# A change to a kernel

A Trainium2 kernel in raw Bass. Each change is traced through the code before it is run; then its result is given, and at the end why.

## The inputs

From the reference program:

~~~python
D_MODEL = 2048
BATCH = 1
SEQ = 256
DEPTH = 2
N_A_LAYERS = DEPTH // 2
N_B_LAYERS = DEPTH - N_A_LAYERS
SSM_WIDTH = D_MODEL // 2
SSM_GROUP = 16
SSM_GROUPS = SSM_WIDTH // SSM_GROUP
SSM_STATE = 64
DT_MIN = 0.001
DT_MAX = 0.1
N_HEADS = 16
HEAD_DIM = 128
N_KV_HEADS = 4
HEADS_PER_KV = N_HEADS // N_KV_HEADS
ATTN_WIDTH = N_HEADS * HEAD_DIM
KV_WIDTH = N_KV_HEADS * HEAD_DIM
N_BRANCH = 3
CMP_BLOCK = 32
CMP_STRIDE = 16
SEL_BLOCK = 64
N_SELECT = 16
WINDOW = 512
Q_BLOCK = 64
B_IN_WIDTH = ATTN_WIDTH * (1 + N_BRANCH) + N_BRANCH * N_HEADS
LN_EPS = 1e-5
DEEPNORM_ALPHA = (2 * DEPTH) ** 0.25
DEEPNORM_BETA = (8 * DEPTH) ** -0.25
MASK_VALUE = -1e30
FORCE_SCORE = 1e6
DEPTH_2 = 1
DIFF_WIDTH = D_MODEL // 2
SB_WIDTH = D_MODEL - DIFF_WIDTH
DIFF_QK_DIM = 64
DIFF_V_DIM = 2 * DIFF_QK_DIM
DIFF_HEADS = DIFF_WIDTH // DIFF_V_DIM
SB_HEAD_DIM = 128
SB_HEADS = SB_WIDTH // SB_HEAD_DIM
D_FF = 4 * D_MODEL
ROPE_THETA = 500000.0
ROPE_FRACTION_DEN = 4
BLOCK_Q = 128
def setup_inputs(seed=0):
    out = dict(first_inputs(seed))
    for name, value in second_inputs(seed + 1).items():
        if name != "x":
            out[name + "_2"] = value
    return out
def setup_inputs(seed=0):
    import zlib
    import numpy as np
    out = dict(_drawn_inputs(seed))
    spreads = {}
    factors = {'a_lam_re': 64.0,
     'a_b_re': 3.596,
     'a_b_im': 3.661,
     'a_c_re': 3.674,
     'a_c_im': 3.496,
     'a_b_glu': 38.178,
     'cmp_pos_k': 61.542,
     'cmp_pos_v': 8.0,
     'lambda_q1_2': 8.0,
     'lambda_k1_2': 8.0}
    for name, (base, spread) in spreads.items():
        noise = np.random.default_rng([zlib.crc32(name.encode()), seed]).standard_normal(out[name].shape)
        drawn = base * np.exp(spread * noise) if base else spread * noise
        out[name] = jnp.asarray(drawn.astype(out[name].dtype))
    for name, factor in factors.items():
        out[name] = (out[name] * factor).astype(out[name].dtype)
    return out
~~~

## The kernel

This version passes the check below. Parts that the changes do not touch are left out, as marked.

~~~python
import math
import numpy as np
import concourse.bass as bass
from concourse import mybir
F32 = mybir.dt.float32
F32R = mybir.dt.float32r
ALU = mybir.AluOpType
ACT = mybir.ActivationFunctionType
AX_X = mybir.AxisListType.X
P = 128
TOK = 256
NT = TOK // P
DM = 2048
KT = DM // P
COLS = 512
SLOTS = 8
SPLIT = 4
# ... lines 18 to 21 left out
PH, NB = 4, TOK // 4
QST = NST // 4
HEADS, KVH, HD = 16, 4, 128
NCMP, CSTRIDE, CBLOCK = 15, 16, 32
# ... lines 26 to 40 left out
U_AIN, U_GLU, U_AOUT, U_KV, U_NSA = 0, 4, 5, 7, 14
U_BOUT, U_QKV, U_WOUT, U_MLP = 30, 34, 46, 50
G_AIN, G_GLU, G_AOUT, G_KV, G_NSA = 0, 4, 6, 10, 16
# ... lines 44 to 53 left out
class Steps:
    def __init__(self, eng, sem):
        self.eng, self.sem, self.base, self.n = eng, sem, 0, 0
    def inc(self, ins):
        ins.then_inc(self.sem, 1)
        self.n += 1
        return self.base + self.n
    def wait(self, value=None):
        self.eng.wait_ge(self.sem, self.base + self.n if value is None else value)
    def link(self, ins):
        self.inc(ins)
        self.wait()
_CONST = {}
# ... lines 67 to 73 left out
def constants():
    c = np.zeros((P, CONST_W), np.float32)
    def put(name, value):
        at, width = _CONST[name]
# ... lines 78 to 88 left out
    pos = np.arange(TOK, dtype=np.float32)
# ... lines 90 to 102 left out
    valid = (n * CSTRIDE + CBLOCK - 1 <= t) & (n < NCMP)
# ... lines 104 to 107 left out
def build(nc, ins, out):
    from contextlib import ExitStack
    ctx = ExitStack()
    base = 16640
    top = [base]
    def at(name, shape, dt, offset):
        return nc.alloc_sbuf_tensor_at(name, shape, dt, offset=offset)
    def sem(name):
        return ctx.enter_context(nc.semaphore(name))
    K1 = 1024
# ... lines 118 to 123 stand in the diff
    HH = at("h_high", [P, KT, TOK], F32R, base + 112 * K1)
    HL = at("h_low", [P, KT, TOK], F32R, base + 128 * K1)
    placed = {}
    def region(start, limit):
        place = [start]
        def take(name, shape, dt=F32):
            size = int(np.prod(shape[1:])) * 4
            t = at(name, shape, dt, base + place[0])
            placed[name] = base + place[0]
# ... lines 133 to 136 left out
    END = 207 * K1 + 500
    small = region(144 * K1, 157 * K1)
    CST = small("constants", [P, CONST_W])
    PR = small("param_rows", [P, 2, P])
    PT = small("param_cols", [P, 2, P])
    TMP = small("transposed_tmp", [P, 2, 2, TOK])
    def const(name):
        a, w = _CONST[name]
        return CST[:, a:a + w]
    ID = const("ident")
# ... lines 147 to 159 left out
    YT = ssm("y_cols", [P, CB, TOK])
# ... lines 161 to 173 left out
    BBC = at("b_powers_compact", [P, 2, QST, PH, 16], F32, placed["z_cols"] + 4 * K1)
    CXC = at("c_powers_compact", [P, 3, 2, QST, 16], F32, placed["z_cols"])
    BASE = at("rotation_base", [P, 2, NST, 16], F32, placed["transposed_tmp"])
    XF = [at("x_cols0", [P, KT // 2, TOK], F32, placed["u_cols"]), at("x_cols1", [P, KT // 2, TOK], F32, base + 112 * K1)]
    CX = [at(f"c_powers{i}", [P, PH, 2, QST, 2, 16], F32, base + (96 + 8 * i) * K1) for i in range(2)]
    GL = at("g_low", [P, CB, TOK], F32R, base + 96 * K1)
    core = region(112 * K1, 144 * K1)
# ... lines 181 to 184 left out
    BB = core("b_powers", [P, 2, QST, PH, 2, 16])
    CC = core("c_compact", [P, 2, NST, 16])
    kv = region(157 * K1, END)
    KS = kv("k_slc_cols", [P, KVH, TOK])
    KW = kv("k_win_cols", [P, KVH, TOK])
    VS = kv("v_slc_rows", [P, NT, COLS])
    VW = kv("v_win_rows", [P, NT, COLS])
    KC = kv("k_cmp_cols", [P, 16, KVH])
# ... lines 193 to 201 stand in the diff
    OB = nsa("branch_out", [P, 3, NT, COLS])
    ZB = nsa("z_tmp", [P, NT, COLS])
    QT = nsa("q_cols", [P, 4, TOK])
    PB_ = nsa("probs", [P, 2, 384])
    PTB = nsa("probs_cols", [P, 2, 384])
    CP = nsa("cmp_probs", [P, 2, 4, 16])
    GATE = nsa("gates", [P, NT, GATES])
    NM = nsa("neg_max", [P, 2, 8])
    RS = nsa("row_sum", [P, 2, 8])
# ... lines 211 to 213 left out
    GT = at("gate_cols", [P, TOK], F32, placed["probs"])
    GW = at("gate_w", [P, KT, GATES], F32, base + kv_end)
    GWS = [at("gate_w_high", [P, KT, GATES], F32R, base + kv_end + 3 * K1),
           at("gate_w_low", [P, KT, GATES], F32R, base + kv_end + 6 * K1)]
    HN = at("normed_rows", [P, NT, DM], F32, base + 173 * K1)
    GB2 = at("gain_bias", [P, 2, DM], F32, base + 181 * K1)
    SQR = at("row_squares_out", [P, COLS], F32, base + 203 * K1)
# ... lines 221 to 234 left out
    SM = att("head_small", [P, 2, 24])
# ... lines 236 to 244 left out
    ACC = [ctx.enter_context(nc.psum_tensor(f"acc{i}", [P, NT, COLS], F32)) for i in range(2)]
    BANKS = [ctx.enter_context(nc.psum_tensor(f"banks{i}", [P, 2, COLS], F32)) for i in range(2)]
    BK = [BANKS[i // 2][:, i % 2, :] for i in range(4)]
# ... lines 248 to 251 left out
    slot_used = sem("slot_used")
    acc_free = sem("acc_free")
    act_part = sem("act_part")
# ... lines 255 to 270 left out
    tab_dve, tab_act = sem("tab_dve"), sem("tab_act")
    zeroed = sem("zeroed")
    glu_bias = sem("glu_bias")
    ring_full, ring_read = sem("ring_full"), sem("ring_read")
    bb_ready, cx_first, cx_ready = sem("bb_ready"), sem("cx_first"), sem("cx_ready")
    bb_spread, cx_spread = sem("bb_spread"), sem("cx_spread")
    diag_ready, decay_ready = sem("diag_ready"), sem("decay_ready")
# ... lines 278 to 283 stand in the diff
    s_full, nm_ready, p_ready = sem("s_full"), sem("nm_ready"), sem("p_ready")
    t_full, pt_ready, o_full, o_read = sem("t_full"), sem("pt_ready"), sem("o_full"), sem("o_read")
    z_tanh, z_used = sem("z_tanh"), sem("z_used")
    rot_raw, rot_full = sem("rot_raw"), sem("rot_full")
    a_full, b_full, c_full = sem("a_full"), sem("b_full"), sem("c_full")
    a_dve, a_act, w_dve = sem("a_dve"), sem("a_act"), sem("w_dve")
    b_act, ss_act, ms_dve, r_pool, on_dve = sem("b_act"), sem("ss_act"), sem("ms_dve"), sem("r_pool"), sem("on_dve")
# ... lines 291 to 324 left out
    def _(sp):
        def slot(unit, s, src, view=None):
            if isinstance(unit, int) and unit == U_AIN + 1:
                sp.wait_ge(slot_used, s + 1)
# ... lines 329 to 331 left out
            sp.dma_start(dst, src).then_inc(raw_in[s], 16)
        def unit_wide(unit, w, col0, row0=0):
# ... lines 334 to 353 left out
        def u_phases(q):
            sp.wait_ge(acc_free, q // 2 + 1)
# ... lines 356 to 374 left out
        sp.wait_ge(slot_used, SLOTS * (U_GLU + 1))
        sp.dma_start(X[:, :, :], x_in).then_inc(x_loaded, 16)
        unit_half(U_AOUT + 1, A_OUT, 2 * COLS)
        for u, c in enumerate(KV_COL):
# ... lines 379 to 381 left out
            for s in range(SLOTS):
                w1 = ins["cmp_w1_k" if s < 4 else "cmp_w1_v"]
                src = w1[bass.ds(1024 * (s % 4), 1024), :].rearrange("(i d) e -> d i e", d=HD)
# ... lines 385 to 394 left out
        for n in range(12):
            half, kind = divmod(n, 6)
# ... lines 397 to 410 left out
    def _(pe):
        def tick(tau, s, mode, pair, kt, start, stop, xh, xl):
            k = s % SPLIT
            pe.wait_ge(lo_ready, tau + 1)
            for j in range(2):
                first, last = start and j == 0, stop and j == 1
                for n, (xa, wa) in enumerate(((xh, WH), (xh, WL), (xl, WH))):
# ... lines 418 to 421 left out
                    else:
                        for m in range(4):
                            ins_ = nc.tensor.matmul(ACC[pair][:, m // 2, (m % 2) * TOK:(m % 2 + 1) * TOK],
                                                    wa[:, k, j, m * P:(m + 1) * P], xa[:, kt + j, :],
                                                    start=first and n == 0 and m % 2 == 0, stop=last and n == 2,
                                                    skip_group_check=True)
            ins_.then_inc(slot_used, 1)
        def gemm(unit, group, mode, xh=XH, xl=XL, ready=None, extras=None, s0=0, s1=SLOTS, kt0=0, parity=None):
            g2 = group if parity is None else parity
            if group >= 2:
                pe.wait_ge(acc_free, group - 1)
            for s in range(s0, s1):
                if ready is not None:
                    ready(s)
                tick(unit * SLOTS + s, s, mode, g2 % 2, kt0 + 2 * (s - s0), s == s0, s == s1 - 1, xh, xl)
                if extras is not None:
                    extras(s)
        def tiles_apart(unit, pair, kt0, start, xh, xl):
            for t in range(NT):
                for s in range(SPLIT, SLOTS):
# ... lines 442 to 449 left out
                    if t:
                        ins_.then_inc(slot_used, 1)
                if t == 0:
                    ins_.then_inc(tile_full, 1)
        def tile_turn(first, n, rows=0):
# ... lines 455 to 457 left out
            pe.wait_ge(tile_rows, rows + 4 * t + b + 1)
# ... lines 459 to 461 left out
        def keep_busy(group, n):
            pe.wait_ge(acc_free, group - 1)
# ... lines 464 to 471 left out
        def transposes(first, rows, ready=None, i0=0, i1=8):
# ... lines 473 to 487 left out
        def whole_tick(s):
            pe.wait_ge(raw_in[s], 16)
            pe.wait_ge(tr_tmp, TR_X + s + 1)
            for j in range(2):
                kt = 2 * s + j
                for m in range(4):
                    ins_ = nc.tensor.matmul(ACC[0][:, m // 2, (m % 2) * TOK:(m % 2 + 1) * TOK], RAW[:, s, j, m * P:(m + 1) * P],
                                            XF[kt // 8][:, kt % 8, :], start=kt == 0 and m % 2 == 0, stop=kt == KT - 1,
                                            skip_group_check=True)
            ins_.then_inc(slot_used, 1)
        pe.wait_ge(const_in, 16)
        x_turn(0)
        def params_turn(n):
# ... lines 501 to 504 left out
            nc.tensor.transpose(ACC[1][:, n, 0:P], PR[:, 1 - n, :], ID).then_inc(params_full, 1)
# ... lines 506 to 509 left out
        def c_turn(n):
# ... lines 511 to 515 left out
            for ri in range(2):
                for cb in range(4):
                    for w in range(2):
                        pick = ID.rearrange("p (s w c) -> p s w c", w=2, c=16)[:, :, w, :]
# ... lines 520 to 522 left out
        def b_turn(q):
            pe.wait_ge(bb_spread, q + 1)
            for n in range(4):
                bank = ring(b_fill(q, n))
                for j in range(4):
                    rows = BB[:, j % 2, 2 * n + j // 2, :, :, :].rearrange("p k w c -> p (k w c)")
                    ins_ = nc.tensor.transpose(bank[:, j * P:(j + 1) * P], rows, ID)
                ins_.then_inc(ring_full, 1)
        def u_turn():
            bank = ring(u_fill())
            pe.wait_ge(acc_free, 1)
# ... lines 534 to 640 left out
        for n, (c, k) in enumerate(GLU_ORDER):
            if k == 0:
                pe.wait_ge(acc_free, G_GLU + c - 1)
# ... lines 644 to 647 left out
        for c in range(3):
            gemm(U_AOUT + c // 2, G_AOUT + c, "rows", HH, HL, s0=4 * (c % 2), s1=4 * (c % 2) + 4, kt0=CB,
                 ready=lambda s, c=c: pe.wait_ge(h_ready, 4 + s + 1) if c == 0 else None)
        pe.wait_ge(acc_free, G_AOUT + 2)
        tiles_apart(U_AOUT + 1, (G_AOUT + 3) % 2, CB, True, HH, HL)
        for n in range(6):
            if n == 4:
                keep_busy(G_KV, 7)
            tile_turn(TR_X1, n)
        keep_busy(G_KV, 4)
# ... lines 658 to 660 left out
        gemm(U_KV, G_KV, "cols", ready=tiles_ready(TR_X1), extras=later_turns)
        gemm(U_KV + 1, G_KV + 1, "cols")
        gemm(U_KV + 2, G_KV + 2, "cols")
        pe.wait_ge(comp_dve, 2)
        for kv_ in range(2):
            for s4 in range(4):
                s = 4 * kv_ + s4
# ... lines 668 to 683 stand in the diff
            ins_ = nc.tensor.matmul(BK[1][0:NCMP, h * HD:(h + 1) * HD], HC[:, 1, 0:NCMP, h], W2[:, 1, :],
                                    start=True, stop=True)
        ins_.then_inc(comp_full, 1)
# ... lines 687 to 693 stand in the diff
                                        start=kt == 0 and n == 0, stop=kt == KT - 1 and n == 2)
        ins_.then_inc(gate_full, 1)
        gemm(U_NSA, G_NSA, "cols")
        pe.wait_ge(gate_tanh, 1)
        pe.wait_ge(ln_cols_in, 32)
        nc.tensor.transpose(BK[2][:, P:P + 32], PR[0:32, 1, :], ID[0:32, 0:32])
        for t in range(NT):
            ins_ = nc.tensor.transpose(BK[2][:, t * GATES:(t + 1) * GATES], GT[0:GATES, t * P:(t + 1) * P], ID[0:GATES, 0:GATES])
        ins_.then_inc(gate_full, 1)
        def rows_turn(g):
            pe.wait_ge(rows_ready, g + 1)
            for i in range(2):
                for j in range(2):
                    for t in range(NT):
                        h = 2 * i + j
                        ins_ = nc.tensor.transpose(BK[i][:, (j * NT + t) * P:(j * NT + t + 1) * P],
                                                   YB[:, t, h * P:(h + 1) * P], ID)
                ins_.then_inc(tr_full, 1)
        def group(g, more):
            def scores(n):
                if n == 0:
                    pe.wait_ge(acc_free, g * 4 + (G_NSA + 1))
# ... lines 716 to 774 left out
        for u in range(3):
            gemm(U_BOUT + u, G_BOUT + u, "rows", HH, HL,
                 ready=(lambda s: pe.wait_ge(split_done, TR_Y + s + 1)) if u == 0 else None,
                 extras=(lambda s: rows_turn(3) if s == 2 else None) if u == 0 else None)
        pe.wait_ge(acc_free, G_BOUT + 2)
# ... lines 780 to 790 left out
                ins_ = nc.tensor.matmul(BK[3][:, t_ * P:(t_ + 1) * P], const("ones"), RD[:, t_, :], start=True, stop=True)
# ... lines 792 to 800 left out
        def diff_scores(n):
            h = n % 4
            if h == 0:
                pe.wait_ge(acc_free, G_QKV + 6 * (n // 4) + 3)
# ... lines 805 to 844 left out
        def sb_scores(n):
            h = n % 4
            if h == 0:
                pe.wait_ge(acc_free, G_QKV + 6 * (n // 4) + 6)
# ... lines 849 to 853 left out
        def sb_sums(n):
# ... lines 855 to 859 left out
            nc.tensor.matmul(BK[1][:, P:TOK], const("ones"), c[:, TOK:384], start=False, stop=True,
                             skip_group_check=True).then_inc(sb_summed, 1)
# ... lines 862 to 898 left out
        def residual_turns(chunk):
            pe.wait_ge(acc_free, G_WOUT + chunk + 1)
# ... lines 901 to 922 left out
        def wide(unit, free, pairs, ready=None, extras=None):
# ... lines 924 to 941 left out
        def quarter(q, first, last):
            g0 = q * 8 + G_MLP
            for j in range(4):
                wide(q * 8 + (U_MLP + j), (g0 - 1, g0) if j == 0 else (g0 + (j - 1), g0 + (j - 1)), (0, 1) if j % 2 == 0 else (2, 3),
                     ready=split_ready(TR_H2) if first and j == 0 else None,
                     extras=(lambda s: residual_turns(3) if s == 0 else None) if first and j == 0 else None)
# ... lines 948 to 960 left out
    def _(act):
# ... lines 962 to 972 left out
        def unit(base_=0, first=None, extras=None, ticks=SLOTS):
            for s in range(ticks):
                high(base_)
                if s == 0 and first is not None:
                    first()
                if extras is not None:
                    extras(s)
        def done(ticks, base_=0):
            act.wait_ge(slot_used, base_ + ticks)
# ... lines 982 to 986 left out
        rows = [(PR[0:32, 1, :], ins["a_lam_re"][0].rearrange("(s w) p -> s (w p)", w=2)),
# ... lines 988 to 990 left out
        for dst, src in rows:
# ... lines 992 to 1045 left out
        def b_copy(q):
            for n in range(4):
# ... lines 1048 to 1050 left out
                nc.scalar.activation(BT[:, 2 * n:2 * n + 2, :, :].rearrange("p s r n -> p (s r n)"), bank[:, :], ACT.Copy).then_inc(ring_read, 1)
        def u_turned():
            bank = filled(u_fill())
            nc.scalar.activation(UP[0][:, :, :].rearrange("p s n -> p (s n)"), bank[:, :], ACT.Copy).then_inc(ring_read, 1)
        def bu_copy(q):
            if q:
                act.wait_ge(inputs_read, q)
            for ri in range(2):
                bank = filled(bu_fill(q, ri))
                nc.scalar.activation(BU[:, ri, :, :].rearrange("p s n -> p (s n)"), bank[:, :], ACT.Copy).then_inc(ring_read, 1)
# ... lines 1061 to 1077 left out
        def decay(q):
            if q >= 2:
                act.wait_ge(scanned, q - 1)
            nc.scalar.activation(DECAY[:, q % 2, :, 1:NB], SP[:, 6, 8 * q:8 * q + 8].unsqueeze(2).to_broadcast([P, QST, NB - 1]),
                                 ACT.Copy).then_inc(decay_ready, 1)
        def u_copy(au):
# ... lines 1084 to 1089 left out
            ins_.then_inc(acc_free, 1)
        def z_epilogue(zu):
            for b in range(2):
                if b == 0:
                    done(SLOTS * (zu + 3))
                nc.scalar.activation(ZT[:, 4 * zu + 2 * b:4 * zu + 2 * b + 2, :].rearrange("p m t -> p (m t)"),
                                     ACC[zu][:, b, :], ACT.Tanh, scale=0.5).then_inc(act_part, 1)
        def gelu(q):
            act.wait_ge(y_full, q + 1)
            nc.scalar.activation(YT[:, 2 * q:2 * q + 2, :].rearrange("p m t -> p (m t)"), BK[3][:, :], ACT.Gelu_apprx_tanh).then_inc(gelu_done, 1)
        def beside(tau):
            if tau == 0:
                params_copy(1, 1)
                act.wait_ge(params_done, 1)
                nc.scalar.activation(SP[:, 0, :], PT[:, 1, 64:96], ACT.Exp).then_inc(tab_act, 1)
# ... lines 1105 to 1199 left out
        for c in range(2):
# ... lines 1201 to 1203 left out
            for m in range(4):
                bias = PT[:, 0, 72 + 4 * c + m:73 + 4 * c + m]
                if c == 0 and m == 0:
                    act.wait_ge(glu_bias, 1)
                nc.scalar.activation(ACC[c][:, m // 2, (m % 2) * TOK:(m % 2 + 1) * TOK], ACC[c][:, m // 2, (m % 2) * TOK:(m % 2 + 1) * TOK],
                                     ACT.Tanh, scale=0.5, bias=bias).then_inc(act_part, 1)
# ... lines 1210 to 1212 left out
        def tile_turned(first, m, row, gain, bias):
# ... lines 1214 to 1217 left out
            for kt in range(k0, k0 + width):
                j = kt - k0
                ins_ = nc.scalar.activation(TMP[:, m % 2, :, :].rearrange("p j t -> p (j t)")[:, j * P:(j + 1) * P],
                                            BK[k0 // 4][:, kt % 4 * P:(kt % 4 + 1) * P], ACT.Identity,
                                            scale=PT[:, row, gain + kt:gain + kt + 1], bias=PT[:, row, bias + kt:bias + kt + 1])
            ins_.then_inc(tr_tmp, 1)
        for m in range(9):
            tile_turned(TR_X1, m, 0, 0, 16)
            if m in (4, 6, 7):
                high(0)
        def half_copy(unit_, group, dst, scale=1.0):
            done(SLOTS * (unit_ + 1))
            nc.scalar.activation(dst, ACC[group % 2][:, 0, :], ACT.Copy, scale=scale).then_inc(act_part, 1)
# ... lines 1231 to 1249 stand in the diff
        act.wait_ge(gate_full, 1)
        nc.scalar.activation(GT[0:GATES, :], BK[3][0:GATES, 0:TOK], ACT.Tanh, scale=0.5).then_inc(gate_tanh, 1)
        def rows_copy(g):
            for i in range(2):
                m = g * 2 + (TR_Y + i)
                act.wait_ge(tr_full, m + 1)
                act.wait_ge(split_done, m - 1)
                nc.scalar.activation(TMP[:, i, :, :], BK[i].rearrange("p (j t) -> p j t", j=2)[:, :, :], ACT.Copy).then_inc(tr_tmp, 1)
        def group(g, more, base_):
            def probs(n):
# ... lines 1260 to 1265 left out
                for t in range(NT):
                    lo, w = (0, P) if t == 0 else (P, TOK)
                    ins_ = nc.scalar.activation(PB_[:, n % 2, lo:lo + w], BK[n % 2][:, lo:lo + w], ACT.Exp,
                                                bias=NM[:, n % 2, t:t + 1], accum_out=RS[:, n % 2, t:t + 1])
                ins_.then_inc(p_ready, 1)
            def turned_probs(n):
# ... lines 1272 to 1274 left out
                if n < 2:
                    nc.scalar.activation(PTC[0:16, n, :], BK[2][0:16, :], ACT.Copy).then_inc(pt_ready, 1)
                else:
                    nc.scalar.activation(PTB[:, n % 2, :], BK[2][:, 0:384], ACT.Copy).then_inc(pt_ready, 1)
            def z_tanh_(j):
                act.wait_ge(slot_used, g * 32 + SLOTS * (U_NSA + 2 + j))
                if j:
                    act.wait_ge(z_used, g * 3 + j)
                for t in range(NT):
                    nc.scalar.activation(ZB[:, t, :], ACC[(1 + j) % 2][:, t, :], ACT.Tanh, scale=0.5).then_inc(z_tanh, 1)
# ... lines 1285 to 1298 left out
        def q_epilogue(g):
            act.wait_ge(slot_used, g * 32 + SLOTS * (U_NSA + 5))
            nc.scalar.activation(flat(QT[:, 0:2, :]), ACC[0][:, 0, :], ACT.Copy, scale=HD ** -0.5).then_inc(act_part, 1)
        done(SLOTS * (U_NSA + 1))
        nc.scalar.activation(flat(QT[:, 0:2, :]), ACC[0][:, 0, :], ACT.Copy, scale=HD ** -0.5).then_inc(act_part, 1)
# ... lines 1304 to 1359 left out
        def second_stage(kind, j, i):
            for h in range(4):
                n = 4 * j + h
                order = 8 * j + (0 if kind == "diff" else 4) + h
                if kind == "diff":
                    if i == 4 * h:
                        for m in range(2):
# ... lines 1367 to 1370 left out
                            for t in range(NT):
                                lo, w = (0, P) if t == 0 else (P, TOK)
                                ins_ = nc.scalar.activation(dst[:, n % 2, lo:lo + w], BK[m][:, lo:lo + w], ACT.Exp,
                                                            bias=SM[:, n % 2, 2 * m + t:2 * m + t + 1],
                                                            accum_out=SM[:, n % 2, 4 + 2 * m + t:5 + 2 * m + t])
                            ins_.then_inc(a_act, 1)
                    if i == 4 * h + 2:
# ... lines 1378 to 1380 left out
                        nc.scalar.activation(PT2[:, n % 2, :], BK[2][:, 0:384], ACT.Copy).then_inc(b_act, 1)
# ... lines 1382 to 1385 left out
                else:
                    if i == 4 * h:
# ... lines 1388 to 1391 left out
                        nc.scalar.activation(a, a, ACT.Ln, bias=1.0).then_inc(sb_act, 1)
# ... lines 1393 to 1432 left out
        for ticks, chunks in ((7, (0, 1)), (8, (2,)), (4, ())):
# ... lines 1434 to 1436 left out
            for c in chunks:
                act.wait_ge(acc_free, G_WOUT + c + 1)
# ... lines 1439 to 1441 left out
        def hidden(q, j):
            act.wait_ge(slot_used, q * 64 + SLOTS * (U_MLP + j + 1))
            for b in range(2):
                if j:
                    act.wait_ge(hid_dve, q * 8 + (2 * j - 1 + b))
                nc.scalar.activation(SUM[:, b, :].rearrange("p (m t) -> p m t", m=2), halves(j, b)[:, :, 1, :], ACT.Copy).then_inc(hid_part, 1)
            for b in range(2):
                act.wait_ge(hid_dve, q * 8 + (2 * j + b + 1))
                kt = 4 * j + 2 * b
                nc.scalar.activation(flat(HH[:, kt:kt + 2, :]), HID[:, b, :], ACT.Copy).then_inc(hid_high, 1)
        def quarter(q, base_, last, extras=None):
            for j in range(8):
                ticks = SLOTS - LEAD if last and j == 7 else SLOTS
                unit(base_, first=(lambda j=j: hidden(q, j - 1)) if 1 <= j <= 4 else None, ticks=ticks,
                     extras=extras if j == 0 else None)
                if last and j >= 5:
                    act.wait_ge(acc_free, G_MLP + 24 + j)
# ... lines 1459 to 1478 left out
    def _(v):
        steps = Steps(v, dve_steps)
        seen = [SLOTS]
        V = nc.vector
# ... lines 1483 to 1490 left out
        def unit(base_=0, first=None, extras=None, ticks=SLOTS):
            for s in range(ticks):
                low(base_)
                if s == 0 and first is not None:
                    first()
                if extras is not None:
                    extras(s)
        def flat(x):
            return x.rearrange("p m t -> p (m t)")
        def f32(x):
            return x.bitcast(F32)
        parts = [0]
        def part():
            parts[0] += 1
            v.wait_ge(act_part, parts[0])
        def split(high, low_, src, sem_=None):
# ... lines 1507 to 1515 left out
        def split_turned(first, i0=0, i1=8):
# ... lines 1517 to 1659 left out
        def turn_states(q, i):
            if i == 0:
                steps.wait()
# ... lines 1663 to 1668 left out
            if i == 2:
                steps.wait()
# ... lines 1671 to 1682 left out
        def z_epilogue(zu):
            for b in range(2):
# ... lines 1685 to 1687 left out
                if b:
                    ins_.then_inc(acc_free, 1)
# ... lines 1690 to 1696 left out
        def beside(tau):
# ... lines 1698 to 1749 left out
            if tau == 13:
                v.wait_ge(params_done, 2)
                V.tensor_scalar(PT[:, 0, 72:80], PT[:, 0, 72:80], 0.5, None, ALU.mult, ALU.bypass).then_inc(glu_bias, 1)
# ... lines 1753 to 1770 left out
        steps.wait()
        for c in range(2):
            for b in range(2):
# ... lines 1774 to 1777 left out
                if b:
                    ins_.then_inc(acc_free, 1)
                    v.wait_ge(acc_free, G_GLU + c + 1)
# ... lines 1781 to 1787 left out
                src = YT[:, 4 * c + 2 * b:4 * c + 2 * b + 2, :].rearrange("p k (i n) -> p k i n", i=PH)
                hi_, lo_ = (x[:, kt:kt + 2, :].rearrange("p k (n i) -> p k i n", i=PH) for x in (HH, HL))
                split(hi_, lo_, src, h_ready)
        def residual(unit_done, pair, chunk, alpha=None):
            v.wait_ge(slot_used, unit_done)
            for t in range(NT):
# ... lines 1794 to 1800 left out
                if t:
                    ins_.then_inc(acc_free, 1)
                else:
                    steps.inc(ins_)
        def chunk_stats(chunk, group):
            v.wait_ge(acc_free, group + 1)
            for t in range(NT):
                steps.inc(V.bn_stats(STATS[:, t, chunk, :], X[:, t, chunk * COLS:(chunk + 1) * COLS]))
        def tile_residual(t, chunk, group, alpha):
            xr = X[:, t, chunk * COLS:(chunk + 1) * COLS]
            ins_ = V.scalar_tensor_tensor(xr, xr, alpha, ACC[group % 2][:, t, :], ALU.mult, ALU.add)
            if t:
                ins_.then_inc(acc_free, 1)
                v.wait_ge(acc_free, group + 1)
# ... lines 1815 to 1818 left out
            V.tensor_scalar(MS[:, t:t + 1], MV[:, t, 1:2], LN_EPS, None, ALU.add, ALU.bypass).then_inc(ms_rows, 1)
        def tile_normed(t, c):
            xr = X[:, t, c * COLS:(c + 1) * COLS]
            V.tensor_scalar(xr, xr, MV[:, t, 0:1], RSTD[:, t:t + 1], ALU.subtract, ALU.mult).then_inc(tile_rows, 1)
# ... lines 1823 to 1833 left out
        def layer_norm(order, group, unit_, first):
# ... lines 1835 to 1840 left out
            v.wait_ge(slot_used, SLOTS * unit_)
# ... lines 1842 to 1854 left out
            for m in range(5, 8):
                tile_split(first, m)
                low(0)
            tile_split(first, 8)
        layer_norm(0, G_AOUT + 3, U_KV, TR_X1)
        def half_copy(unit_, group, dst, scale=1.0):
            part()
# ... lines 1862 to 1898 stand in the diff
        steps.wait()
        v.wait_ge(comp_full, 1)
        steps.inc(V.tensor_copy(KC[:, 0:NCMP, :].rearrange("p n h -> p (n h)"), BK[0][:, 0:NCMP * KVH]))
        V.tensor_copy(VC[0:NCMP, :, :].rearrange("p h d -> p (h d)"), BK[1][0:NCMP, :]).then_inc(comp_dve, 1)
        unit(first=lambda: half_copy(U_KV + 5, G_KV + 4, flat(KW[:, 2:4, :])))
        v.wait_ge(natural_done, 1)
        v.wait_ge(gw_in, 16)
        steps.link(V.tensor_copy(GWS[0][:, :, :], GW[:, :, :]))
        V.tensor_tensor(GWS[1][:, :, :], GW[:, :, :], f32(GWS[0][:, :, :]), ALU.subtract).then_inc(gate_split, 1)
        unit(first=lambda: half_copy(U_KV + 6, G_KV + 5, VW[:, 1, :]))
        steps.inc(V.memset(PTC[:, :, :], 0.0))
        v.wait_ge(gate_full, 2)
        for i in range(2):
            ins_ = V.tensor_tensor(PT[:, 1, 16 * i:16 * i + 16], BK[2][:, P + 16 * i:P + 16 * i + 16], PT[:, 0, 32:48], ALU.mult)
# ... lines 1913 to 1920 left out
        steps.wait()
# ... lines 1922 to 1926 left out
        def group(g, more, base_):
            def maxima(n):
                v.wait_ge(s_full, g * 10 + (n + 1))
                if n < 2:
                    c = CP[:, n, :, :]
                    bias = const("cmp_bias")[:, 16 * n:16 * n + 16].unsqueeze(1).to_broadcast([P, 4, 16])
                    steps.link(V.tensor_tensor(c, BK[n][:, 0:64].rearrange("p (h n) -> p h n", h=4), bias, ALU.add))
                    steps.link(V.tensor_reduce(NM[:, n, 0:4], c, AX_X, ALU.max))
                    V.tensor_tensor(c, c, NM[:, n, 0:4].unsqueeze(2).to_broadcast([P, 4, 16]), ALU.subtract).then_inc(nm_ready, 1)
# ... lines 1936 to 1955 left out
            def outputs(n):
                steps.wait()
# ... lines 1958 to 1966 left out
            def z_epilogue(j):
                v.wait_ge(o_read, g * 10 + (2, 6, 10)[j])
                for t in range(NT):
# ... lines 1970 to 1972 left out
                    if t:
                        ins_.then_inc(acc_free, 1)
                        v.wait_ge(acc_free, g * 4 + (G_NSA + 2 + j))
# ... lines 1976 to 2003 left out
        def q_epilogue(g, share):
            v.wait_ge(act_part, share)
            v.wait_ge(slot_used, g * 32 + SLOTS * (U_NSA + 5))
            V.tensor_scalar(flat(QT[:, 2:4, :]), ACC[0][:, 1, :], HD ** -0.5, None, ALU.mult, ALU.bypass).then_inc(acc_free, 1)
# ... lines 2008 to 2050 left out
        def rotary_tables():
# ... lines 2052 to 2055 left out
            steps.wait()
# ... lines 2057 to 2066 left out
        def rotary(n):
            group = [G_QKV, G_QKV + 1, G_QKV + 6, G_QKV + 7][n]
            dst = (DQ, KR)[n % 2]
            for b in range(2):
# ... lines 2071 to 2077 left out
                if n % 2:
                    for m in range(2):
                        half = slice(64 * m, 64 * m + 64)
# ... lines 2081 to 2085 left out
                if b:
                    ins_.then_inc(acc_free, 1)
                else:
                    steps.link(ins_)
        def qkv_epilogue(n):
# ... lines 2091 to 2096 left out
            v.wait_ge(slot_used, SLOTS * (U_QKV + n + 1))
            if j and kind == 3:
                v.wait_ge(c_full, 8)
            for b in range(2):
# ... lines 2101 to 2104 left out
                if b:
                    ins_.then_inc(acc_free, 1)
# ... lines 2107 to 2126 left out
        def second_stage(kind, j, i):
            for h in range(4):
# ... lines 2129 to 2160 left out
                else:
                    if j and i == 4 * h + 8:
                        mean_square(order)
                    if i == 4 * h:
# ... lines 2165 to 2168 left out
                        V.scalar_tensor_tensor(a, b, 2.0, s_, ALU.mult, ALU.subtract).then_inc(sb_abs, 1)
# ... lines 2170 to 2245 left out
        def hidden(q, j):
            for b in range(2):
# ... lines 2248 to 2251 left out
                if b:
                    ins_.then_inc(acc_free, 1)
                else:
                    steps.inc(ins_)
            for b in range(2):
                if b:
                    v.wait_ge(acc_free, q * 8 + (G_MLP + j + 1))
                else:
                    steps.wait()
# ... lines 2261 to 2264 left out
            for b in range(2):
                kt = 4 * j + 2 * b
                v.wait_ge(hid_high, q * 8 + (2 * j + b + 1))
                V.tensor_tensor(flat(HL[:, kt:kt + 2, :]), HID[:, b, :], f32(flat(HH[:, kt:kt + 2, :])), ALU.subtract).then_inc(h_ready, 1)
        def quarter(q, base_, last, extras=None):
# ... lines 2270 to 2298 left out
        def last_tile(t):
            xr = X[:, t, 3 * COLS:]
            if t:
                v.wait_ge(slot_used, SLOTS * (U_MLP + 32))
# ... lines 2303 to 2317 left out
    def _(pool):
        GP = nc.gpsimd
        steps = Steps(pool, pool_steps)
# ... lines 2321 to 2323 left out
        rows = [(PR[0:16, 0, :], tiles(ins["ln_g"][0])), (PR[16:32, 0, :], tiles(ins["ln_b"][0])),
# ... lines 2325 to 2328 left out
        for dst, src in rows:
            pool.dma_start(dst, src).then_inc(params_in, 16)
# ... lines 2331 to 2341 left out
        def gains(dst, name, layer, cols):
            src = ins[name][layer] if layer is not None else ins[name]
# ... lines 2344 to 2348 left out
        for half in range(2):
# ... lines 2350 to 2354 left out
            if half == 0:
# ... lines 2356 to 2358 left out
            pool.wait_ge(gain_in, 32 * (half + 1))
            if half == 0:
                steps.n = 1
            for n in range(4):
                t, part_ = n % 2, slice(n // 2 * COLS, (n // 2 + 1) * COLS)
                xr = X[:, t, half * DM // 2 + n // 2 * COLS:half * DM // 2 + (n // 2 + 1) * COLS]
                pool.wait_ge(slot_used, U_KV * SLOTS + 3 + 16 * half + 4 * n)
                steps.link(GP.tensor_tensor(xr, xr, GB[:, 0, part_], ALU.mult))
                pool.wait_ge(slot_used, U_KV * SLOTS + 5 + 16 * half + 4 * n)
                ins_ = GP.tensor_tensor(xr, xr, GB[:, 1, part_], ALU.add)
                if half and n == 3:
                    ins_.then_inc(natural_done, 1)
                else:
# ... lines 2372 to 2378 stand in the diff
        for i, name in enumerate(("ln_g", "ln_b")):
            pool.dma_start(GB2[:, i, :], ins[name][1].partition_broadcast(P)).then_inc(gain_in, 16)
        for m in range(2):
            GP.memset(DK[64 - 64 * m:128 - 64 * m, m, :, :], 0.0).then_inc(zeroed, 1)
            pool.wait_ge(zeroed, 6 + m)
        for i, name in enumerate(("lambda_q1_2", "lambda_k1_2", "lambda_q2_2", "lambda_k2_2")):
            pool.dma_start(LAM4[:, i, :], ins[name][0].partition_broadcast(P)).then_inc(lam_in, 16)
# ... lines 2386 to 2392 left out
        def second_stage(kind, j, i):
            for h in range(4):
# ... lines 2395 to 2399 left out
                else:
                    if j and i == 4 * h + 8:
                        head_rsqrt(order)
                    if i == 4 * h + 5:
                        pool.wait_ge(sb_act, 3 * n + 3)
                        d = SA[:, n % 2, :].rearrange("p (b q) -> p b q", b=3)[:, 0:3:2, :]
                        GP.tensor_tensor(d, d, const("strict").unsqueeze(1).to_broadcast([P, 2, P]), ALU.mult).then_inc(f_pool, 1)
# ... lines 2407 to 2436 left out
~~~

## The check

Each version is built for the chip and then run in the instruction-level simulator with its race detector on. The run must end, and the outputs must be finite and agree with the reference within bounds. A version can fail by a data race, a semaphore race, a deadlock, NaN or inf, wrong values, a read of memory that it has not written, or a refusal by the build. The simulator fills memory that was never written with NaN and refuses most reads of bytes that still belong to an earlier tile.

## Change 1, to the kernel above

~~~diff
--- before.py
+++ after.py
@@ -118,6 +118,7 @@
     RAW = at("raw", [P, SLOTS, 2, COLS], F32, base)
     WH = at("w_high", [P, SPLIT, 2, COLS], F32R, base + 32 * K1)
     WL = at("w_low", [P, SPLIT, 2, COLS], F32R, base + 48 * K1)
+    WHL = at("w_both", [P, 2, SPLIT, 2, COLS], F32R, base + 32 * K1)
     XX = at("x_high_low", [P, KT, 2, TOK], F32R, base + 64 * K1)
     XH, XL = (XX[:, :, part, :] for part in range(2))
     X = at("x_rows", [P, NT, DM], F32, base + 96 * K1)
@@ -193,9 +194,10 @@
     VC = kv("v_cmp_rows", [P, KVH, HD])
     kv_end = (157 + 16) * K1 + 256 + 2048
     comp = region(kv_end, END)
-    KVC = comp("kv_cmp", [P, 2, TOK, 2, KVH + 1], F32R)
+    KVS = comp("kv_sums", [P, 10, COLS])
+    KVC = at("kv_cmp", [P, 2, 2, CSTRIDE, TOK // CSTRIDE, 2, KVH], F32R, base + 112 * K1)
     GB = comp("gain_bias_half", [P, 2, DM // 2])
-    HS = comp("cmp_sums", [P, 2, NCMP, KVH + 1])
+    HS = comp("cmp_rows", [P, 2, P])
     HC = comp("cmp_hidden", [P, 2, 16, KVH])
     W2 = comp("cmp_w2", [P, 2, HD])
     nsa = region(kv_end, END)
@@ -278,6 +280,7 @@
     inputs_read, scanned = sem("inputs_read"), sem("scanned")
     u_in = [sem(f"u_in{i}") for i in range(1, PH)]
     hs_ready, taps_done, y_full = sem("hs_ready"), sem("taps_done"), sem("y_full")
+    kv_added, kv_high, comp_turned = sem("kv_added"), sem("kv_high"), sem("comp_turned")
     comp_full, comp_act, comp_dve = sem("comp_full"), sem("comp_act"), sem("comp_dve")
     gate_split, gate_full, gate_tanh = sem("gate_split"), sem("gate_full"), sem("gate_tanh")
     gw_in = sem("gw_in")
@@ -668,16 +671,26 @@
                 pe.wait_ge(lo_ready, (U_KV + 3) * SLOTS + s + 1)
                 for i8 in range(8):
                     i = 8 * s4 + i8
-                    first, last = i == 0, i == 31
-                    for n, wa in enumerate((WH, WL)):
-                        w = wa[:, s % SPLIT, :, :].rearrange("p k (i e) -> p (k i) e", e=HD)[:, i8, :]
-                        r = KVC[:, kv_, i:i + CSTRIDE * (NCMP - 1) + 1:CSTRIDE, :, :].rearrange("p n s h -> p n (s h)")
-                        o = BK[kv_][:, 0:NCMP * 2 * (KVH + 1)].rearrange("p (n r) -> p n r", n=NCMP)
-                        ins_ = nc.tensor.matmul(o, w, r, start=first and n == 0, stop=last and n == 1)
+                    half, i16 = divmod(i, CSTRIDE)
+                    rows = KVC[:, kv_, half, i16, half:half + NCMP, :, :].rearrange("p n s h -> p (n s h)")
+                    ins_ = nc.tensor.matmul(BK[kv_][0:8 * NCMP, 0:2 * P], rows, WHL[:, :, s % SPLIT, i8 // 4, i8 % 4 * P:(i8 % 4 + 1) * P],
+                                            start=i == 0, stop=i == 31)
                 ins_.then_inc(slot_used, 1)
-        gemm(U_KV + 4, G_KV + 3, "rows")
+        def comp_turn(s):
+            if s:
+                return
+            pe.wait_ge(comp_act, 4)
+            pick = ID[0:8 * NCMP, 0:8 * NCMP].rearrange("p (n s h) -> p n s h", s=2, h=KVH)
+            for kv_ in range(2):
+                for w in range(2):
+                    for part_ in range(2):
+                        ins_ = nc.tensor.matmul(BK[2][:, 64 * kv_:64 * kv_ + NCMP * KVH].rearrange("p (n h) -> p n h", h=KVH),
+                                                KVS[0:8 * NCMP, 8 + kv_, w * P:(w + 1) * P], pick[:, :, part_, :],
+                                                start=kv_ + w + part_ == 0, stop=w + part_ == 2, skip_group_check=True)
+            ins_.then_inc(comp_turned, 1)
+        gemm(U_KV + 4, G_KV + 3, "rows", extras=comp_turn)
         pe.wait_ge(kvp_in, 32)
-        pe.wait_ge(comp_act, 2)
+        pe.wait_ge(comp_act, 6)
         nc.tensor.matmul(BK[0][:, 0:NCMP * KVH], W2[:, 0, :], HC[:, 0, 0:NCMP, :].rearrange("p n h -> p (n h)"),
                          start=True, stop=True)
         for h in range(KVH):
@@ -687,7 +700,7 @@
         gemm(U_KV + 5, G_KV + 4, "cols")
         gemm(U_KV + 6, G_KV + 5, "rows")
         pe.wait_ge(gate_split, 1)
-        pe.wait_ge(comp_dve, 4)
+        pe.wait_ge(comp_dve, 3)
         for kt in range(KT):
             for n, (xa, wi) in enumerate(((XH, 0), (XH, 1), (XL, 0))):
                 ins_ = nc.tensor.matmul(BK[3][0:GATES, 0:TOK], GWS[wi][:, kt, :], xa[:, kt, :],
@@ -1231,19 +1244,28 @@
         def flat(x):
             return x.rearrange("p m t -> p (m t)")
         def kvc_high(n):
-            done(SLOTS * (U_KV + n + 1))
-            for b in range(2):
-                nc.scalar.activation(KVC[:, n, :, 0, 2 * b:2 * b + 2].rearrange("p t h -> p h t"),
-                                     ACC[(G_KV + n) % 2][:, b, :].rearrange("p (h t) -> p h t", h=2), ACT.Copy).then_inc(act_part, 1)
+            for k in range(4):
+                b, half = divmod(k, 2)
+                if k < 3:
+                    act.wait_ge(kv_added, 3 * n + k + 1)
+                else:
+                    act.wait_ge(acc_free, G_KV + n + 1)
+                nc.scalar.activation(KVC[:, n, half, :, :, 0, 2 * b:2 * b + 2].rearrange("p i n h -> p h n i"),
+                                     KVS[:, 4 * n + k, :].rearrange("p (h n i) -> p h n i", h=2, i=CSTRIDE), ACT.Copy).then_inc(kv_high, 1)
         unit(ticks=SLOTS - 3)
         unit(first=lambda: kvc_high(0))
         unit(first=lambda: kvc_high(1))
         unit(first=lambda: half_copy(U_KV + 2, G_KV + 2, flat(KS[:, 0:2, :])))
         unit()
-        act.wait_ge(comp_dve, 3)
+        done(SLOTS * (U_KV + 4))
+        for kv_ in range(2):
+            for w in range(2):
+                nc.scalar.activation(KVS[0:8 * NCMP, 8 + kv_, w * P:(w + 1) * P], BK[kv_][0:8 * NCMP, w * P:(w + 1) * P],
+                                     ACT.Copy).then_inc(comp_act, 1)
+        act.wait_ge(comp_turned, 1)
         for i in range(2):
-            nc.scalar.activation(HC[:, i, 0:NCMP, :], HS[:, i, :, 0:KVH], ACT.Gelu_apprx_tanh,
-                                 bias=HS[:, i, 0, KVH:KVH + 1]).then_inc(comp_act, 1)
+            nc.scalar.activation(HC[:, i, 0:NCMP, :].rearrange("p n h -> p (n h)"), BK[2][:, 64 * i:64 * i + NCMP * KVH],
+                                 ACT.Gelu_apprx_tanh).then_inc(comp_act, 1)
         unit(first=lambda: half_copy(U_KV + 4, G_KV + 3, VS[:, 0, :]))
         unit(first=lambda: half_copy(U_KV + 5, G_KV + 4, flat(KW[:, 0:2, :])))
         unit(first=lambda: half_copy(U_KV + 6, G_KV + 5, VW[:, 0, :]))
@@ -1862,37 +1884,36 @@
             v.wait_ge(slot_used, SLOTS * (unit_ + 1))
             ins_ = V.tensor_scalar(dst, ACC[group % 2][:, 1, :], scale, None, ALU.mult, ALU.bypass)
             ins_.then_inc(acc_free, 1)
-        def kvc_low(n):
-            for b in range(2):
-                part()
-                hi_, lo_ = (KVC[:, n, :, part_, 2 * b:2 * b + 2].rearrange("p t h -> p h t") for part_ in range(2))
-                ins_ = V.tensor_tensor(lo_, ACC[(G_KV + n) % 2][:, b, :].rearrange("p (h t) -> p h t", h=2), f32(hi_), ALU.subtract)
-                if b:
-                    ins_.then_inc(acc_free, 1)
-                else:
-                    steps.inc(ins_)
+        def kv_pieces(x):
+            return x.rearrange("p (h n i) -> p h n i", h=2, i=CSTRIDE)
+        def kvc_add(n):
+            pos = (PT[:, 0, 80:112], PT[:, 1, 96:128])[n]
+            v.wait_ge(slot_used, SLOTS * (U_KV + n + 1))
+            for k in range(4):
+                b, half = divmod(k, 2)
+                shift = pos[:, CSTRIDE * half:CSTRIDE * (half + 1)].unsqueeze(1).unsqueeze(1).to_broadcast([P, 2, TOK // CSTRIDE, CSTRIDE])
+                V.tensor_tensor(kv_pieces(KVS[:, 4 * n + k, :]), kv_pieces(ACC[(G_KV + n) % 2][:, b, :]), shift,
+                                ALU.add).then_inc(kv_added if k < 3 else acc_free, 1)
+        def kvc_low(n, k):
+            b, half = divmod(k, 2)
+            v.wait_ge(kv_high, 4 * n + k + 1)
+            if k < 3:
+                v.wait_ge(kv_added, 3 * n + k + 1)
+            else:
+                v.wait_ge(acc_free, G_KV + n + 1)
+            hi_, lo_ = (KVC[:, n, half, :, :, part_, 2 * b:2 * b + 2].rearrange("p i n h -> p h n i") for part_ in range(2))
+            ins_ = V.tensor_tensor(lo_, kv_pieces(KVS[:, 4 * n + k, :]), f32(hi_), ALU.subtract)
+            if k == 3:
+                ins_.then_inc(comp_dve, 1)
+            else:
+                steps.inc(ins_)
+        def kvc_lows(n):
+            return lambda s: kvc_low(n, s - 1) if 1 <= s <= 4 else None
         unit(ticks=SLOTS - 3)
-        unit(first=lambda: kvc_low(0))
-        def positions():
-            kvc_low(1)
-            v.wait_ge(acc_free, G_KV + 2)
-            for i, src in enumerate((PT[:, 0, 80:112], PT[:, 1, 96:128])):
-                for part_ in range(2):
-                    steps.inc(V.tensor_scalar(KVC[:, i, :, part_, KVH].rearrange("p (b t) -> p b t", b=2),
-                                              const("ones").unsqueeze(1).to_broadcast([P, 2, P]), 0.0, None, ALU.mult, ALU.bypass))
-                steps.wait()
-                hi_, lo_ = (KVC[:, i, 0:CBLOCK, part_, KVH] for part_ in range(2))
-                steps.link(V.tensor_copy(hi_, src))
-                V.tensor_tensor(lo_, src, f32(hi_), ALU.subtract).then_inc(comp_dve, 1)
-        unit(first=positions)
+        unit(first=lambda: kvc_add(0), extras=kvc_lows(0))
+        unit(first=lambda: kvc_add(1), extras=kvc_lows(1))
         unit(first=lambda: half_copy(U_KV + 2, G_KV + 2, flat(KS[:, 2:4, :])))
         unit()
-        v.wait_ge(slot_used, SLOTS * (U_KV + 4))
-        for i in range(2):
-            sums = BK[i][:, 0:NCMP * 2 * (KVH + 1)].rearrange("p (n s h) -> p n s h", n=NCMP, s=2)
-            steps.link(V.tensor_copy(HS[:, i, :, :], sums[:, :, 1, :]))
-            ins_ = V.tensor_tensor(HS[:, i, :, :], HS[:, i, :, :], sums[:, :, 0, :], ALU.add)
-            (steps.inc if i == 0 else (lambda x: x.then_inc(comp_dve, 1)))(ins_)
         unit(first=lambda: half_copy(U_KV + 4, G_KV + 3, VS[:, 1, :]))
         steps.inc(V.memset(KC[:, NCMP:16, :], 0.0))
         steps.inc(V.memset(VC[:, :, :], 0.0))
@@ -2372,7 +2393,7 @@
                     steps.inc(ins_)
         for i, name in enumerate(("ln_g", "ln_b")):
             pool.dma_start(PR[16 * i:16 * i + 16, 1, :], tiles(ins[name][1])).then_inc(ln_cols_in, 16)
-        pool.wait_ge(comp_dve, 4)
+        pool.wait_ge(comp_dve, 3)
         pool.dma_start(GW[:, :, :], B_IN[:, ZW * 4:ZW * 4 + GATES].rearrange("(k p) n -> p k n", p=P)).then_inc(gw_in, 16)
         pool.wait_ge(tr_full, TR_Y + 8)
         pool.wait_ge(o_read, 40)
~~~

### Trace

1. Hunks in order.
 - WHL: a second name over WH and WL, base+32K to 64K.
 - KVS [P,10,512] takes the comp space at kv_end. KVC moves to base+112K, with dims (kv, half, i, n, part, h). HS becomes [P,2,128].
 - Semaphores kv_added, kv_high and comp_turned are new.
 - PE: compression matmuls now use KVC as stationary and WHL as moving operand, into BK[0] and BK[1]. `comp_turn` is new (BK[2]), called through `extras` of the U_KV+4 gemm. The comp_act wait goes from 2 to 6, and the gate's comp_dve wait from 4 to 3.
 - ACT: `kvc_high` reads KVS; four copies into KVS[8..9]; Gelu reads BK[2].
 - DVE: `kvc_add`, `kvc_low` and `kvc_lows` replace `positions` and the HS sums.
 - Pool: comp_dve wait 4 becomes 3.

2. Space. KVS 20480 + GB 8192 + HS 1024 + HC 512 + W2 1024 = 31232 bytes. kv_end is 173·1024+2304 = 179456, so the end is 210688. END is 207·1024+500 = 212468. It fits, with 1780 bytes left.

3. Does KVC at 112K meet live data? It is 2·2·16·16·2·4·4 = 32768 bytes, exactly HH and HL. Their A_OUT readers precede the U_KV gemm on PE. DVE's `kvc_add(0)` waits for `slot_used` ≥ 8·(U_KV+1), and ACT writes KVC only after `kv_added` or `acc_free` from that add. MATMULs complete in program order by the Trainium skill's TensorE page, so the old readers are finished.

4. Index check. For i=17: half=1, i16=1, rows n+1, hence token 16(n+1)+1 = 16n+17, as wanted. For i=0 it is token 16n, and for i=31 token 16n+31. The stationary has 15·2·4 = 120 columns and the moving operand 2·128, which fills the 256 output columns of BK[kv_][0:120]. The output slice is flat and the moving slice is 3-D with equal element counts; no printed line shows a builder check on this.

5. Counts. `kv_added` is raised 3 times per n and `acc_free` once, so ACT's 3n+k+1 and G_KV+n+1 match. `kv_high` is raised 4 per n, matching 4n+k+1. `comp_dve` gets 1 and 2 from k=3 of each n, then 3 from the VC copy; PE waits 2 and 3, Pool 3. `act_part` loses four increments and four `part()` calls together. The `share` passed to `q_epilogue` is set in lines left out.

6. `comp_turn` arithmetic. Its rows are (n,s,h), and `pick[:, :, part_, :]` selects one s; summing over w and part_ gives all four high/low products. Only the first of the eight matmuls has start. The second kv_ uses columns 64–123, whose bits that start left clear, so its first write overwrites and the rest add. This is the skill's allowed pattern of one `first_mm` and disjoint columns.

7. Where does `comp_turn` sit on PE? `gemm` runs, for each s, `tick(...)` and then `extras(s)`. With `if s: return`, it acts at s=0. PE therefore does tick (U_KV+4, 0), then blocks at `pe.wait_ge(comp_act, 4)`. Ticks 1 to 7 of U_KV+4 stand behind that wait in PE's one instruction stream.

8. Who supplies comp_act 1 to 4? ACT's four copies into KVS[8..9], printed after the fifth `unit` call of this section: `unit(ticks=SLOTS - 3)`, the kvc_high(0) unit, the kvc_high(1) unit, the half_copy unit, `unit()`, then `done(SLOTS * (U_KV + 4))` and the copies. So all highs of the fifth call come first in ACT's stream.

9. How far do those highs reach? The body of `high` is left out, but a bound follows from printed lines. In the passing kernel, the second call issues one high, then `kvc_high(0)` waits `done(SLOTS * (U_KV + 1))`. PE cannot finish U_KV without a high for each of its eight ticks, so that one high is for tick (U_KV, 7) or later.
 Calls two to four have 8 highs each, so the fifth call's last high is 31 ticks after it: (U_KV+4, 6) at the earliest.
 The actual lead looks like 3. `SLOTS - LEAD` shortens the final unit, and the highs after m=4, 6 and 7 fit ticks 3, 4 and 5 of U_KV. The last high would then be (U_KV+5, 2).

10. What must a high wait for? WH has `SPLIT = 4` places and `tick` uses `k = s % SPLIT`. A high for (U_KV+4, 6) overwrites WH[2], which PE reads in tick (U_KV+4, 2). With lead 3, (U_KV+5, 2) overwrites what tick (U_KV+4, 6) reads. A correct write must follow that tick's `slot_used`, the signal that PE has finished reading.
 Only tick 0 of U_KV+4 has been signalled, so ACT stops inside the fifth call: at the high for (U_KV+4, 5), which needs tick 1.

11. Can anything break the circle? PE at `comp_turn(0)` needs comp_act=4. ACT's copies need the fifth call finished. The fifth call needs `slot_used` for ticks that PE would run after `comp_turn(0)`.
 DVE cannot supply them: it raises `comp_dve` and `lo_ready` but neither comp_act nor PE's tick signal, and its own unit runs behind the same ticks.
 The removed arrangement had no such circle. PE ran the whole U_KV+4 gemm before `pe.wait_ge(comp_act, 2)`, so ACT could finish its unit before it touched HC. The changed line moves a comp_act wait seven ticks earlier, while the ACT producer stays after `unit()`.

12. Correction to step 10: because `high` is not printed, its exact wait is inferred from the four-place buffer. If it had no such wait, the passing kernel would overwrite weights that PE may still be reading. The circle needs only that the overwrite of WH[1] follow tick (U_KV+4, 1), whichever semaphore expresses it.

13. Remaining places. BK[2]'s earlier readers, ACT's `tile_turned` copies, precede comp_act=4 in ACT's FIFO. KVS[0:120, 8..9] is written by ACT on the partitions and columns that `comp_turn` reads. The Gelu waits `comp_turned`, and PE's W2 use waits comp_act 6. These orders are sound, but unreached.

14. Weighing. Layout, arithmetic and counts close. The fault in steps 7 to 11 holds on every schedule, since PE and ACT each follow one fixed stream. It should appear as PE stopped after tick (U_KV+4, 0) and ACT stopped on a weight slot. Lesser risks are the flat output slice at the build and the hidden `share`. The forecast is a deadlock.

Verdict before the run: it deadlocks (chance of passing: 7 in 100).

### Result

The version read memory that it had not written, or went out of bounds.

~~~text
RuntimeError: Attempt to read data for sbuf tensor w_both_52 (id: 9) accessed memory that's potentially conflicting with
  - w_high_50 (line 114, 
~~~

## Trying a fix

The message says that a read through `w_both_52` met bytes held by `w_high_50`; the rest is cut. `WHL`, `WH` and `WL` are three `at(...)` allocations over `base + 32 * K1` to 64K. The weight halves are likely written through the old names, since `high` and `low` are not printed, while the compression matmul reads through the new allocation that change 1 added. Equal addresses do not make one tensor. A repair needs one owner: keep `WHL` and take `WH` and `WL` as its views, as `XH` and `XL` come from `XX`. That keeps the combined moving operand. The wait of steps 7 to 11 lies behind it: `comp_turn` waits for `comp_act` 4 after tick 0, while ACT's fifth `unit` likely needs tick 6. It belongs after tick 7.

~~~diff
--- before.py
+++ after.py
@@ -117,7 +117,6 @@
     K1 = 1024
     RAW = at("raw", [P, SLOTS, 2, COLS], F32, base)
-    WH = at("w_high", [P, SPLIT, 2, COLS], F32R, base + 32 * K1)
-    WL = at("w_low", [P, SPLIT, 2, COLS], F32R, base + 48 * K1)
     WHL = at("w_both", [P, 2, SPLIT, 2, COLS], F32R, base + 32 * K1)
+    WH, WL = (WHL[:, part, :, :, :] for part in range(2))
     XX = at("x_high_low", [P, KT, 2, TOK], F32R, base + 64 * K1)
     XH, XL = (XX[:, :, part, :] for part in range(2))
@@ -678,5 +677,5 @@
                 ins_.then_inc(slot_used, 1)
         def comp_turn(s):
-            if s:
+            if s < SLOTS - 1:
                 return
             pe.wait_ge(comp_act, 4)
~~~

Writes and reads of the split weights now belong to one tensor at the same addresses, so the refused read should go. After tick 7 ACT has every `slot_used` count its fifth `unit` likely needs, makes the four copies, and PE proceeds; no count or space total changes. The risks are left-out lines that need `WH` or `WL` as allocations, and the hidden `share` of `q_epilogue`. Neither looks probable, so a pass is favoured. Chance of passing: 82 in 100.

The patched version passed the check.

The run confirms that the build and the simulator, not a chip, accept the patched version; neither hunk was tested alone. The view of `WHL` leaves addresses and instructions as they were and settles only which tensor owns the bytes. On a chip that hunk changes nothing. The move of `comp_turn` changes PE's order: the turn now follows ticks 1 to 7 of U_KV+4. How early it could stand is a guess at the left-out `high`.

## Why change 1 failed

The rule comes from the check's statement: most reads are refused while their bytes still belong to an earlier tile. `WHL` is new in change 1 and every printed use of it is a read; the left-out lines are the same in both versions, so they cannot write through it either. Before the change the loop `for n, wa in enumerate((WH, WL))` read under the two old names. Each part is 4·2·512·4 = 16384 bytes, so the views keep parts 0 and 1 at +32K and +48K. PE still waits `lo_ready` before these reads, the same wait as before the change and at the same addresses, so the new name alone would not harm a chip.

A second rule concerns `comp_turn`. An engine may not wait for a count whose producer, before it raises it, needs something that the waiting engine does only after that wait. Before the change PE ran the whole U_KV+4 gemm ahead of `pe.wait_ge(comp_act, 2)`. Whether the old place would have hung was never run, because the refusal came first.

The trace in hindsight. Step 1 recorded `WHL` as "a second name over WH and WL", and no later step asked who writes under that name. Step 4 checked the operand's shape but not which tensor its bytes had been written through. The separate allocation and the check's rule showed the refusal before the run.

Step 14 then said that the layout closes, which was false for `WHL`. It forecast a deadlock in U_KV+4, although this read stands in the compression loop at U_KV+3, ahead of `comp_turn` on PE.

The circle of steps 7 to 11 rests on a wait inside `high` that was inferred, so no run confirms it. The patched version passes with the turn after tick 7, which agrees with that reading but does not prove it. The sum of step 2, the 32768 bytes of step 3 and the counts of step 5 recount correctly.

To carry over. When a change lays a second allocated tensor over bytes that existing names write, check that each read uses the tensor that wrote them; a view of one allocation passes where an equal address under another name is refused by this simulator.
